# A change to a kernel

A Trainium2 kernel in Tile. Each change is traced through the code before it is run; then its result is given, and at the end why.

## The inputs

From the reference program:

~~~python
D_MODEL = 1024
BATCH = 1
SEQ = 256
DEPTH = 2
N_A_LAYERS = DEPTH // 2
N_B_LAYERS = DEPTH - N_A_LAYERS
DN_ALPHA = (2.0 * DEPTH) ** 0.25
DN_BETA = (8.0 * DEPTH) ** -0.25
LN_EPS = 1e-5
HEAD_NORM_EPS = 1e-6
MIX_WIDTH = D_MODEL
MEM_LEN = 256
MEM_HEADS = 4
MEM_HEAD_DIM = D_MODEL // 16
MEM_WIDTH = MEM_HEADS * MEM_HEAD_DIM
GLA_HEADS = 4
GLA_DV = (MIX_WIDTH - MEM_WIDTH) // GLA_HEADS
GLA_DK = GLA_DV // 2
GLA_GATE_RANK = 16
GLA_TAU = 16.0
GLA_CHUNK = 64
GLA_QK_WIDTH = GLA_HEADS * GLA_DK
GLA_V_WIDTH = GLA_HEADS * GLA_DV
DIL_PAIRS = ((128, 1), (512, 4), (2048, 16))
DIL_GROUPS = len(DIL_PAIRS)
DIL_SLOTS = 6
DIL_HEAD_DIM = (MIX_WIDTH - MEM_WIDTH) // DIL_SLOTS
DIL_BLOCK = 128
DIL_Q_WIDTH = DIL_GROUPS * DIL_SLOTS * DIL_HEAD_DIM
DIL_KV_WIDTH = DIL_SLOTS * DIL_HEAD_DIM
PEER_N_KEYS = 128
PEER_EXPERTS = PEER_N_KEYS * PEER_N_KEYS
PEER_HEADS = 8
PEER_TOPK = 16
PEER_QDIM = 256
PEER_HALF = PEER_QDIM // 2
PEER_TOKEN_BLOCK = 128
A_IN_WIDTH = A_M1
def setup_inputs(seed: int = 0) -> dict:
    key = jax.random.key(seed)
    ks = jax.random.split(key, 20)
    n = jax.random.normal
    D = D_MODEL
    return {
        'x': n(ks[0], (BATCH, SEQ, D), jnp.float32),
        'mem': n(ks[1], (BATCH, MEM_LEN, D), jnp.float32),
        'a_w_in': n(ks[2], (N_A_LAYERS, D, A_IN_WIDTH), jnp.float32) * D ** -0.5,
        'a_w_gate2': n(ks[3], (N_A_LAYERS, GLA_GATE_RANK, GLA_QK_WIDTH), jnp.float32) * GLA_GATE_RANK ** -0.5,
        'a_b_gate': 0.02 * n(ks[4], (N_A_LAYERS, GLA_QK_WIDTH), jnp.float32),
        'a_norm_g': 1.0 + 0.02 * n(ks[5], (N_A_LAYERS, GLA_V_WIDTH), jnp.float32),
        'b_w_in': n(ks[6], (N_B_LAYERS, D, B_IN_WIDTH), jnp.float32) * D ** -0.5,
        'shared_w_kv': n(ks[7], (D, 2 * DIL_KV_WIDTH), jnp.float32) * D ** -0.5,
        'w_mem_kv': n(ks[8], (DEPTH, D, 2 * MEM_WIDTH), jnp.float32) * D ** -0.5,
        'w_out': n(ks[9], (DEPTH, MIX_WIDTH, D), jnp.float32) * (MIX_WIDTH ** -0.5 * DN_BETA),
        'ln_mix_g': 1.0 + 0.02 * n(ks[10], (DEPTH, D), jnp.float32),
        'ln_mix_b': 0.02 * n(ks[11], (DEPTH, D), jnp.float32),
        'ln_ffn_g': 1.0 + 0.02 * n(ks[12], (DEPTH, D), jnp.float32),
        'ln_ffn_b': 0.02 * n(ks[13], (DEPTH, D), jnp.float32),
        'peer_w_q': n(ks[14], (DEPTH, D, PEER_HEADS * PEER_QDIM), jnp.float32) * D ** -0.5,
        'peer_sub_keys': n(ks[15], (DEPTH, 2, PEER_N_KEYS, PEER_HALF), jnp.float32) * PEER_HALF ** -0.5,
        'peer_u': n(ks[16], (DEPTH, PEER_EXPERTS, D), jnp.float32) * D ** -0.5,
        'peer_v': n(ks[17], (DEPTH, PEER_EXPERTS, D), jnp.float32) * (DN_BETA * PEER_HEADS ** -0.5),
    }
def setup_inputs(seed=0):
    import zlib
    import numpy as np
    out = dict(_drawn_inputs(seed))
    spreads = {}
    factors = {'a_b_gate': 8.0, 'a_norm_g': 22.514, 'mem': 2.753}
    for name, (base, spread) in spreads.items():
        noise = np.random.default_rng([zlib.crc32(name.encode()), seed]).standard_normal(out[name].shape)
        drawn = base * np.exp(spread * noise) if base else spread * noise
        out[name] = jnp.asarray(drawn.astype(out[name].dtype))
    for name, factor in factors.items():
        out[name] = (out[name] * factor).astype(out[name].dtype)
    return out
~~~

## The kernel

This version passes the check below. Parts that the changes do not touch are left out, as marked.

~~~python
import math
from contextlib import ExitStack
import concourse.bass as bass
import concourse.tile as tile
from concourse import mybir
from concourse.masks import make_identity
from concourse._compat import with_exitstack
F32 = mybir.dt.float32
F32R = mybir.dt.float32r
F16 = mybir.dt.float16
I32 = mybir.dt.int32
U32 = mybir.dt.uint32
AF = mybir.ActivationFunctionType
ALU = mybir.AluOpType
AX = mybir.AxisListType
PSUM = bass.MemoryType.PSUM
P = 128
D = 1024
T = 256
NT = 2
NC = 8
ALPHA = 4.0 ** 0.25
LN_EPS = 1e-5
HEAD_EPS = 1e-6
G_HEADS, G_DK, G_DV, G_RANK, G_CHUNK = 4, 96, 192, 16, 64
A_Q, A_K, A_V, A_R, A_G, A_M = 0, 384, 768, 1536, 2304, 2320
SLOTS = 6
HEADS, TOPK, KEYS = 8, 16, 128
CAND = 16 + 15 * 8
CH = 32
RAW, SPL = 3, 4
LOAD, SPLIT = 2, 3
LATE = 3
MS, GA, DE = 1, 1, 4
BETW = 2
WARM = (16, 5)
RT = 4
ABUF = 3
GSC = 2048.0
GS = 8
HEAD = 5
SLICE = 64
GHW = (1.14, 0.6, 0.6, 0.6)
class Trunk:
    def __init__(self, ctx, tc, args, out):
        self.ctx, self.tc, self.nc = ctx, tc, tc.nc
        self.a, self.out = args, out
        self.ev = []
        self.nw2 = self.nsplit = 0
        self.owed = []
        self.cons = ctx.enter_context(tc.tile_pool(name="cons", bufs=1))
        self.st = ctx.enter_context(tc.tile_pool(name="st", bufs=2))
        self.dr = ctx.enter_context(tc.tile_pool(name="dr", bufs=1, space=bass.MemoryType.DRAM))
    def do(self, f, *a):
        self.ev.append(("do", f, a, False, 0.0))
    def fill(self, weight, f, *a):
        self.ev.append(("do", f, a, True, weight))
    def free(self, k):
        self.ev.append(("free", k))
    def block(self, kind, src, use, part=0):
        self.ev.append(("blk", kind, src, use, part))
    def take(self):
        e, self.ev = self.ev, []
        return e
    @staticmethod
    def merge(main, side):
        whole = sum(e[4] for e in side)
        res, k, got = [], 0, 0.0
        for i, e in enumerate(main):
            res.append(e)
            while k < len(side) and got + side[k][4] / 2 <= (i + 1) * whole / len(main):
                got += side[k][4]
                res.append(side[k])
                k += 1
        return res + side[k:]
    @staticmethod
    def weave(main, plan):
        res, n = [], -1
        for e in main:
            res.append(e)
            if e[0] == "blk":
                n += 1
                for at, steps in plan:
                    if at == n:
                        res += steps
        return res
    def step(self, f, *a):
        return [("do", f, a, False, 0.0)]
    def drive(self, ev):
        blocks = [e for e in ev if e[0] == "blk"]
# ... lines 91 to 97 left out
        def load(upto):
            nonlocal loaded
            while loaded < min(len(loads), upto):
                raw[loaded] = self.load(loads[loaded][1], loads[loaded][2])
                loaded += 1
# ... lines 103 to 108 left out
        def splits(upto):
            nonlocal split
            while split < min(len(blocks), upto, caps[0] if caps else upto):
                load(unit[split] + 1)
                self.settle()
                done[split] = self.split(*blocks[split][1:3], raw[unit[split]], blocks[split][4])
                split += 1
        self.ahead = lambda: load(RAW)
        post, later = None, None
        for e in ev:
            if e[0] == "free":
# ... lines 120 to 124 left out
                continue
            if e[0] == "do":
                if not e[3]:
                    while post or later:
                        if later:
                            later()
                        later, post = (post() if post else None), None
                e[1](*e[2])
                continue
            self.settle()
            load(unit[at] + 1 + LOAD)
            splits(at + 1 + SPLIT)
            if later:
                later()
            later = post() if post else None
            post = e[3](*done.pop(at))
# ... lines 141 to 145 left out
    def settle(self):
        for f in self.owed:
            f()
        self.owed = []
    def load(self, kind, src):
        nc = self.nc
        r = self.st.tile([P, 2 * D], F32, name="raw", tag="raw", bufs=RAW)
# ... lines 153 to 172 left out
    def split(self, kind, src, r, part):
# ... lines 174 to 185 left out
        def lo(*a):
            if kind[1:] == "d":
                self.owed.append(lambda: nc.vector.tensor_tensor(*a))
            else:
                (nc.vector if vector else nc.gpsimd).tensor_tensor(*a)
        if kind[0] == "u":
            l = self.st.tile([P, 8, 4, 32], F32R, name="ul", tag="sl", bufs=SPL)
            h = self.st.tile([P, 8, 4, 32], F32R, name="uh", tag="sh", bufs=SPL)
            t = self.st.tile([P, 8, 4, 32], F32, name="ut", tag="ut", bufs=2)
            nc.vector.transpose(t, r.rearrange("p (j c q) -> p c j q", j=4, c=NC))
            nc.scalar.activation(h, t, AF.Copy)
            lo(l, t, h, ALU.subtract)
            return h.rearrange("p c j q -> p c (j q)"), l.rearrange("p c j q -> p c (j q)")
        h = self.st.tile([P, D], F32R, name="vh", tag="sh", bufs=SPL)
        l = self.st.tile([P, D], F32R, name="vl", tag="sl", bufs=SPL)
        if cols:
            h, l = (x[:, :NC * n].rearrange("p (c n) -> p c n", c=NC) for x in (h, l))
        nc.scalar.activation(h, r, AF.Copy)
        lo(l, r, h, ALU.subtract)
        return h, l
    def mm3(self, out, sh, sl, mh, ml, start, stop, skip=False):
        mm = self.nc.tensor.matmul
        mm(out, lhsT=sh, rhs=mh, start=start, stop=False, skip_group_check=skip)
        mm(out, lhsT=sh, rhs=ml, start=False, stop=False, skip_group_check=skip)
        mm(out, lhsT=sl, rhs=mh, start=False, stop=stop, skip_group_check=skip)
    def w(self, shape=None, name="w"):
        return self.pa.tile(shape or [P, 512], F32, name=name, tag="w", bufs=3 if self.wide else 4)
    def w2(self, shape=None, name="w2"):
        if "acc" in self.s:
            return self.w(shape, name)
        self.nw2 = (self.nw2 + 1) % 4
        if self.wide:
            return self.pa.tile(shape or [P, 512], F32, name=name, tag="acc%d" % (self.nw2 % 2), bufs=1)
        return self.pa.tile(shape or [P, 512], F32, name=name, tag="acc%d%d" % divmod(self.nw2, 2), bufs=1)
    def proj_t(self, x, src, kind="vc", evac=None, part=0, late=False):
        def use(wh, wl):
            xh, xl = x()
            ps = self.w(name="pt")[:wh.shape[2], :T]
            for c in range(NC):
                self.mm3(ps, wh[:, c], wl[:, c], xh[:, c], xl[:, c], c == 0, c == NC - 1)
            return lambda: evac(ps) if late else (evac(ps), None)[1]
        self.block(kind, src, use, part)
# ... lines 228 to 244 left out
    def consts(self):
        nc, c = self.nc, self.cons
        self.ident = c.tile([P, P], F32, name="ident")
        make_identity(nc, self.ident)
        self.ident16 = c.tile([P, P], F16, name="ident16")
        nc.vector.tensor_copy(self.ident16, self.ident)
        self.places = c.tile([P, TOPK, TOPK], F16, name="places")
        nc.gpsimd.iota(self.places, pattern=[[1, TOPK], [0, TOPK]], base=0, channel_multiplier=0,
                       allow_small_or_imprecise_dtypes=True)
        self.eps_ln = c.tile([P, 1], F32, name="eps_ln")
        nc.vector.memset(self.eps_ln, LN_EPS)
        self.eps_hd = c.tile([P, 1], F32, name="eps_hd")
        nc.vector.memset(self.eps_hd, HEAD_EPS)
        self.keysT = c.tile([P, 2, P], F32, name="keysT")
        self.kmT = c.tile([P, 2, T], F32, name="kmT")
        self.vm = c.tile([P, NT, 256], F32, name="vm")
        self.away = self.dr.tile([P, CH, T], F32, name="away")
        self.gates = self.dr.tile([T // GS, P, 3, GS * CH], F32, name="later")
        self.spill = [self.dr.tile([T, D], F32, name=f"spill{i}") for i in range(3)]
    def root(self, s, v, scale, eps):
        n = v.shape[1]
        self.nc.scalar.activation(s[:, n:2 * n], v, AF.Sqrt, bias=eps, scale=scale)
    def newton(self, out, s, v, scale, eps):
        nc, n = self.nc, v.shape[1]
        ve, t, y = (s[:, n * k:n * k + n] for k in range(3))
        nc.vector.tensor_scalar(ve, v, scale, eps, op0=ALU.mult, op1=ALU.add)
        nc.vector.reciprocal(y, t)
        if n == 1:
            nc.vector.tensor_scalar(t, y, ve, y, op0=ALU.mult, op1=ALU.mult)
        else:
            for k in range(n):
                c = slice(k, k + 1)
                nc.vector.tensor_scalar(t[:, c], y[:, c], ve[:, c], y[:, c], op0=ALU.mult, op1=ALU.mult)
        nc.vector.tensor_scalar(t, t, -0.5, 1.5, op0=ALU.mult, op1=ALU.add)
        for k in range(n):
            c = slice(k, k + 1)
            nc.vector.tensor_scalar(out[:, c], t[:, c], y[:, c], None, op0=ALU.mult)
    def pair(self, pool, tag):
        return (pool.tile([P, NC, T], F32R, name=tag + "h", tag=tag + "h", bufs=1),
                pool.tile([P, NC, T], F32R, name=tag + "l", tag=tag + "l", bufs=1))
    def transposed(self, dst, src, t):
        nc = self.nc
        h, l = dst
        ts = slice(P * t, P * t + P)
        for c in range(0, NC, 4):
            ps = self.w2([P, 4, P], name="tp")
            for k in range(4):
                nc.tensor.transpose(ps[:, k], src[:, P * (c + k):P * (c + k + 1)], self.ident)
            nc.scalar.activation(h[:, c:c + 4, ts], ps, AF.Copy)
            nc.vector.tensor_tensor(l[:, c:c + 4, ts], ps, h[:, c:c + 4, ts], ALU.subtract)
    def ln_load(self, g, b, n, tag):
# ... lines 296 to 299 left out
        else:
            r = s["ln"] = (s.pop("rows") if "rows" in s else
                           self.pl.tile([P, 7, D], F32, name="rows", tag=tag, bufs=3 if tag == "big" else 1))
# ... lines 303 to 307 left out
    def ln_parts(self, n, t):
        v = D if n == 1 else 256 * (2 if t == 0 else 3)
        return slice(0, v), slice(v, D)
    def ln_sums(self, n, t):
# ... lines 312 to 314 left out
        mv = s["mv", t] = self.cons.tile([P, 8], F32, name="mv", tag="mv", bufs=2)
        nm = mv[:, 2:3]
        for k in range(2):
            z = x[:, 512 * k:512 * k + 512]
            nc.vector.scalar_tensor_tensor(z, z, ALPHA, s["acc"][t][k], op0=ALU.mult, op1=ALU.add,
                                           accum_out=mv[:, k:k + 1])
        nc.vector.tensor_scalar(nm, mv[:, 0:1], mv[:, 1:2], -1.0 / D, op0=ALU.add, op1=ALU.mult)
        nc.scalar.activation(s["squares"], x, AF.Square, bias=nm, accum_out=mv[:, 3:4])
        self.root(mv[:, 5:8], mv[:, 3:4], 1.0 / D, self.eps_ln)
        v = self.ln_parts(n, t)[0]
        nc.vector.scalar_tensor_tensor(y[:, v], x[:, v], nm, r[:, 0, v], op0=ALU.add, op1=ALU.mult)
    def ln_side(self, n, t):
        nc, r, nm = self.nc, self.s["ln"], self.s["mv", t][:, 2:3]
        x, y, w = r[:, 2 + t], r[:, 4 + t], self.ln_parts(n, t)[1]
        nc.scalar.activation(y[:, w], x[:, w], AF.Identity, bias=nm)
        nc.gpsimd.tensor_tensor(y[:, w], y[:, w], r[:, 0, w], ALU.mult)
    def ln_root(self, n, t):
        nc, mv = self.nc, self.s["mv", t]
        rs = mv[:, 4:5]
        self.newton(rs, mv[:, 5:8], mv[:, 3:4], 1.0 / D, LN_EPS)
        y, w = self.s["ln"][:, 4 + t], self.ln_parts(n, t)[1]
        if n != 1:
            nc.scalar.activation(y[:, w], y[:, w], AF.Copy, scale=rs)
    def ln_norm(self, n, t):
        nc, s = self.nc, self.s
# ... lines 340 to 342 left out
        if n % 2:
            if n != 1:
                nc.gpsimd.tensor_tensor(x[:, w], y[:, w], b[:, w], ALU.add)
            for p in [slice(0, 512), slice(512, v.stop)] if n == 3 and t else [v]:
                nc.vector.scalar_tensor_tensor(x[:, p], y[:, p], rs, b[:, p], op0=ALU.mult, op1=ALU.add)
            return
        x = x.rearrange("p (c i q) -> p i c q", c=8, q=32)
        for k in range(4):
            yk, bk = (a[:, 256 * k:256 * k + 256].rearrange("p (c q) -> p c q", q=32) for a in (y, b))
            if 256 * k < v.stop:
                nc.vector.scalar_tensor_tensor(x[:, k], yk, rs, bk, op0=ALU.mult, op1=ALU.add)
            else:
                nc.gpsimd.tensor_tensor(x[:, k], yk, bk, ALU.add)
    def warm(self, n):
        ps, h = self.w(name="warm"), self.s["catT"][0]
        for k in range(n):
            self.nc.tensor.matmul(ps, lhsT=h[:, 0, :P], rhs=h[:, 0:2], start=True, stop=True)
    def ln_turn(self, n, t):
        r = self.s["ln"]
        if t == 0:
            self.xT = self.pair(self.cons, "xT")
        self.transposed(self.xT, r[:, 2 + t], t)
    def ln_out(self, n, t):
        nc, r = self.nc, self.s["ln"]
        y = r[:, 2 + t]
        if n % 2 == 0:
            y = r[:, 4 + t]
            nc.scalar.activation(y.rearrange("p (i c q) -> p c i q", c=8, q=32),
                                 r[:, 2 + t].rearrange("p (c i q) -> p c i q", c=8, q=32), AF.Copy)
        for w in ([slice(0, 512), slice(512, D)] if n == 3 and t else [slice(0, D)]):
            (nc.sync if n == 3 else nc.scalar).dma_start(out=(self.out[0] if n == 3 else self.spill[n])[P * t:P * t + P, w], in_=y[:, w])
    def finish(self, n, between=None):
        self.do(self.ln_sums, n, 0)
        if n != 1:
            self.do(self.ln_side, n, 0)
        self.do(self.ln_root, n, 0)
        self.do(lambda: [f() for f in self.s.pop("late")])
        if n % 2 == 0:
            self.do(self.warm, WARM[0])
        self.do(self.ln_sums, n, 1)
        self.do(self.ln_norm, n, 0)
        if n != 1:
            self.do(self.ln_side, n, 1)
        if n == 3:
            self.do(self.ln_out, n, 0)
        self.do(self.ln_root, n, 1)
        self.do(self.ln_norm, n, 1)
        self.do(self.s.pop, "acc")
        if n < 3:
            turns = [("do", self.ln_turn, (n, t), False, 0.0) for t in range(NT)]
            if between:
                head = self.take()
                between()
                self.ev = head + self.weave(self.take(), [(BETW, turns)])
            else:
                self.ev += turns[:1]
                self.do(self.warm, WARM[1])
                self.free(1)
                self.ev += turns[1:]
                self.free(2)
            self.do(self.ln_out, n, 0)
        self.do(self.ln_out, n, 1)
    def acc(self):
        if self.wide:
            both = [self.pa.tile([P, 2, 512], F32, name=f"acc{t}", tag=f"acc{t}", bufs=1) for t in range(NT)]
            return [[a[:, k] for k in range(2)] for a in both]
        return [[self.pa.tile([P, 512], F32, name=f"acc{t}{k}", tag=f"acc{t}{k}", bufs=1)
                 for k in range(2)] for t in range(NT)]
    def row_blocks(self, lhs, src, i, n, part=0, kind="v"):
        mm = self.nc.tensor.matmul
        first, last = i == 0, i == n - 1
        def tile(ah, al, vh, vl, t):
            acc = self.s["acc"][t]
            steps = [(a, v, k, st, sp)
                     for a, v, st, sp in ((ah, vh, first, False), (ah, vl, False, False), (al, vh, False, last))
                     for k in range(2)]
            if last:
                steps.sort(key=lambda e: e[2])
            for a, v, k, st, sp in steps:
                mm(acc[k], lhsT=a[:, P * t:P * t + P], rhs=v[:, 512 * k:512 * k + 512], start=st, stop=sp)
        def use(vh, vl):
            ah, al = lhs()
            tile(ah, al, vh, vl, 0)
            if i == n - LATE:
                one = self.cons.tile([P, 1], F32, name="one", tag="one", bufs=1)
                self.nc.scalar.activation(one, self.eps_ln, AF.Sqrt)
            if i < n - LATE:
                tile(ah, al, vh, vl, 1)
            else:
                self.s.setdefault("late", []).append(lambda: tile(ah, al, vh, vl, 1))
        self.block(kind, src, use, part)
    def mem_start(self, x, pair):
        s = self.s
        s["memT"] = pair
        for t in range(NT):
            self.transposed(pair, x[:, t], t)
    def mem_turn(self, x, dst):
        nc = self.nc
        self.s["memT"] = dst
        for t in range(NT):
            for c in range(0, NC, 4):
                ps = self.w2([P, 4, P], name="tp")
                for k in range(4):
                    nc.tensor.transpose(ps[:, k], x[:, t, P * (c + k):P * (c + k + 1)], self.ident)
                nc.scalar.activation(dst[:, c:c + 4, P * t:P * t + P], ps, AF.Copy)
    def mem_kv(self, l):
        nc, s = self.nc, self.s
        W = self.a["w_mem_kv"][l]
        for j in range(2):
            self.proj_t(lambda: s["memT"], W[:, :256], kind="vq", part=j,
                        evac=lambda ps, j=j: nc.scalar.activation(self.kmT[:, j], ps, AF.Copy))
        self.proj_n(lambda: s["memT"], W[:, 256:512],
                    lambda t, ps: nc.scalar.activation(self.vm[:, t], ps, AF.Copy))
    def mem_kv_plain(self, l):
        nc, s, mm = self.nc, self.s, self.nc.tensor.matmul
        W, hold = self.a["w_mem_kv"][l], {}
        def use_k(j, r):
            ps = self.w(name="pt")[:, :T]
            for c in range(NC):
                mm(ps, lhsT=r[:, c], rhs=s["memT"][:, c], start=c == 0, stop=c == NC - 1)
            return lambda: (nc.scalar.activation(self.kmT[:, j], ps, AF.Copy), None)[1]
        def use_v(part, r):
            for t in range(NT):
                if part == 0:
                    hold[t] = self.w(name="pn")
                for c in range(4):
                    k = 4 * part + c
                    mm(hold[t][:, :256], lhsT=s["memT"][:, k, P * t:P * t + P], rhs=r[:, c],
                       start=k == 0, stop=k == NC - 1)
            if part:
                return lambda: ([nc.scalar.activation(self.vm[:, t], hold[t][:, :256], AF.Copy)
                                 for t in range(NT)], None)[1]
        for j in range(2):
            self.block("fq", W[:, :256], lambda r, _, j=j: use_k(j, r), j)
        for part in range(2):
            self.block("fn", W[:, 256:512], lambda r, _, part=part: use_v(part, r), part)
    def mem_q(self, W):
        nc, s = self.nc, self.s
        def evac(j, ps):
            if j == 0:
                s["qmT"] = self.pl.tile([P, 2, T], F32, name="qmT")
            nc.scalar.activation(s["qmT"][:, j], ps, AF.Copy)
        for j in range(2):
            self.proj_t(lambda: self.xT, W, kind="vq", part=j, evac=lambda ps, j=j: evac(j, ps))
    def mem_attn(self, at):
        nc, s = self.nc, self.s
        def softmax(h):
# ... lines 490 to 496 left out
            mx = pl.tile([P, 3, NT], F32, name="mmx", tag="mmx", bufs=2)
            nc.vector.tensor_reduce(mx[:, 0], sc, AX.X, ALU.max, negate=True)
            nc.vector.tensor_scalar(mx[:, 0], mx[:, 0], 0.125, None, op0=ALU.mult)
            p = pl.tile([P, NT, T], F32, name="mp", tag="mp", bufs=4)
# ... lines 501 to 507 left out
        def turn(h):
            p = s.pop(("mp", h))
            pt = self.w2([P, NT, T], name="mpt")
            for m in range(NT):
                for t in range(NT):
                    nc.tensor.transpose(pt[:, m, P * t:P * t + P], p[:, t, P * m:P * m + P], self.ident)
            pT = s["mpT", h] = self.pl.tile([P, NT, T], F32, name="mpT", tag="mpT", bufs=2)
            nc.scalar.activation(pT, pt, AF.Copy)
        def mix(j):
            po = self.w2(name="mo")
            for h in (2 * j, 2 * j + 1):
                pT = s.pop(("mpT", h))
                b = 64 * (h % 2)
                for m in range(NT):
                    nc.tensor.matmul(po[b:b + 64, :T], lhsT=self.vm[:, m, 64 * h:64 * h + 64], rhs=pT[:, m],
                                     start=m == 0, stop=m == 1)
            self.to_cat(6 + j, po[:, :T])
# ... lines 525 to 527 left out
    def cat(self):
        s = self.s
        if "catT" not in s:
            s["catT"] = self.pair(self.pl, "mcT")
        return s["catT"]
    def to_cat(self, c, src):
        nc = self.nc
        h, l = self.cat()
        nc.scalar.activation(h[:, c], src, AF.Copy)
        nc.vector.tensor_tensor(l[:, c], src, h[:, c], ALU.subtract)
    def keys(self, l):
        nc = self.nc
        sk = self.pl.tile([P, 2, P], F32, name="sk")
        nc.sync.dma_start(out=sk, in_=self.a["peer_sub_keys"][l].rearrange("p n e -> n p e"))
        ps = self.w2([P, 2, P], name="kt")
        for p in range(2):
            nc.tensor.transpose(ps[:, p], sk[:, p], self.ident)
        nc.scalar.activation(self.keysT, ps, AF.Copy)
    def w_out(self, l):
        s, a = self.s, self.a
        def start():
            s["acc"] = self.acc()
            self.ln_load(a["ln_mix_g"][l], a["ln_mix_b"][l], 2 * l, "rows")
        self.do(start)
        for i, c in enumerate((6, 7, 0, 1, 2, 3, 4, 5)):
            self.row_blocks(lambda c=c: (s["catT"][0][:, c], s["catT"][1][:, c]),
                            a["w_out"][l, P * (c - i % 2):P * (c - i % 2) + 2 * P], i, NC, i % 2)
    def layer_a(self):
        nc, s, a = self.nc, self.s, self.a
        W = a["a_w_in"][0]
        xT = lambda: self.xT
        H = G_HEADS
        def start():
            pl = self.pl
            r = s["x"] = pl.tile([P, 6, D], F32, name="rows")
# ... lines 563 to 566 left out
            s["w2"] = pl.tile([G_RANK, 384], F32, name="w2")
            nc.sync.dma_start(out=s["w2"], in_=a["a_w_gate2"][0])
            s["bg"] = pl.tile([1, 384], F32, name="bg")
            nc.sync.dma_start(out=s["bg"], in_=a["a_b_gate"])
            s["one"] = pl.tile([1, P], F32, name="one")
            nc.vector.memset(s["one"], 1.0)
            tri = s["tri"] = pl.tile([P, P], F32, name="tri")
# ... lines 574 to 580 left out
            s["gT"] = pl.tile([G_RANK, T], F32, name="gT")
            s["cum"] = pl.tile([G_DK, H, T], F32, name="cum")
            for n in ("ep", "em", "ee"):
                s[n] = pl.tile([G_DK, H, T], F32, name=n)
            s["ken"] = pl.tile([P, NT, H, G_DK], F32, name="ken")
            s["vv"] = pl.tile([P, NT, 768], F32, name="vv")
            s["rr"] = pl.tile([P, NT, 768], F32, name="rr")
            s["o"] = pl.tile([P, NT, 768], F32, name="o")
            s["at"] = pl.tile([P, NT, H, P], F32, name="at")
            s["S"] = pl.tile([G_DK, H, 3, G_DV], F32, name="S")
            s["L"] = pl.tile([P, NT, 384], F32, name="L")
            s["ng"] = pl.tile([P, 768], F32, name="ng")
        self.do(start)
        def more():
            for t in range(NT):
                nc.sync.dma_start(out=s["x"][:, 4 + t], in_=a["mem"][0, P * t:P * t + P])
        def norm_g():
            nc.sync.dma_start(out=s["ng"], in_=a["a_norm_g"][0].unsqueeze(0).to_broadcast([P, 768]))
        self.proj_t(xT, W[:, A_G:A_G + G_RANK], evac=lambda ps: nc.scalar.activation(s["gT"], ps, AF.Copy))
        def gate():
            e = self.pl.tile([P, NT, 384], F32, name="lse")
            ps = [self.w2(name="gp")[:, :384] for t in range(NT)]
            for t in range(NT):
                nc.tensor.matmul(ps[t], lhsT=s["gT"][:, P * t:P * t + P], rhs=s["w2"], start=True, stop=False)
                nc.tensor.matmul(ps[t], lhsT=s["one"], rhs=s["bg"], start=False, stop=True)
                nc.scalar.activation(e[:, t], ps[t], AF.Abs)
            nc.scalar.activation(e, e, AF.Exp, scale=-1.0)
            nc.scalar.activation(e, e, AF.Ln, bias=1.0)
            for t in range(NT):
                nc.vector.scalar_tensor_tensor(s["L"][:, t], ps[t], 0.0, e[:, t], op0=ALU.min, op1=ALU.subtract)
        def decay():
# ... lines 612 to 627 left out
            dec = s["dec"] = self.pl.tile([G_DK, 4 * H], F32, name="dec")
            nc.vector.tensor_copy(dec.unsqueeze(2),
                                  s["ep"].rearrange("p h (n c) -> p (h n) c", c=G_CHUNK)[:, :, G_CHUNK - 1:])
        def qk(h, ps, is_q):
            if is_q:
                nc.vector.scalar_tensor_tensor(s["ep"][:, h], ps, G_DK ** -0.5, s["ep"][:, h],
                                               op0=ALU.mult, op1=ALU.mult)
            else:
                nc.vector.tensor_tensor(s["ee"][:, h], ps, s["ee"][:, h], ALU.mult)
                nc.vector.tensor_tensor(s["em"][:, h], ps, s["em"][:, h], ALU.mult)
# ... lines 638 to 647 left out
        def attn(t):
            ps = self.w2([P, H, P], name="ga")
            for h in range(H):
                nc.tensor.matmul(ps[:, h], lhsT=s["em"][:, h, P * t:P * t + P],
                                 rhs=s["ep"][:, h, P * t:P * t + P], start=True, stop=True)
            nc.gpsimd.memset(s["at"][:, t], 0.0)
            for h in range(H):
                nc.vector.copy_predicated(s["at"][:, t, h], s["tri"].bitcast(U32), ps[:, h])
        def ken(t):
            ps = self.w2(name="kn")[:, :384].rearrange("p (h k) -> p h k", h=H)
            for h in range(H):
                nc.tensor.transpose(ps[:, h], s["ee"][:, h, P * t:P * t + P], self.ident[:G_DK, :G_DK])
            nc.scalar.activation(s["ken"][:, t], ps, AF.Copy)
# ... lines 661 to 677 left out
        def outs(t, h2):
# ... lines 679 to 690 left out
            ss = self.pl.tile([P, 5, 2], F32, name="ss", tag="ss", bufs=2)
# ... lines 692 to 700 left out
        def mixT(c):
            ps = self.w2(name="mx")
            for t in range(NT):
                nc.tensor.transpose(ps[:, P * t:P * t + P], s["o"][:, t, P * c:P * c + P], self.ident)
            self.to_cat(c, ps[:, :T])
        def silu(t, ps, j):
            r = s["rr"][:, t, 256 * j:256 * j + 256]
            nc.scalar.activation(r, ps, AF.Silu)
            nc.gpsimd.tensor_tensor(r, r, s["ng"][:, 256 * j:256 * j + 256], ALU.mult)
# ... lines 710 to 720 left out
        ev = self.weave(self.take(), plan)
        self.finish(0)
        return ev + self.take()
    def layer_b(self):
        nc, s, a = self.nc, self.s, self.a
        W, KV = a["b_w_in"][0], a["shared_w_kv"]
        xT = lambda: self.xT
        def masks(t):
            pl, n = self.pl, P * (t + 1)
            m = s["mask", t] = pl.tile([P, 3, n], F32, name=f"mask{t}")
            d = pl.tile([P, T], I32, name="mi", tag="mi", bufs=2)[:, :n]
            nc.gpsimd.iota(d, pattern=[[-1, n]], base=P * t, channel_multiplier=1)
            nc.gpsimd.memset(m[:, 0], 0.0)
            nc.gpsimd.affine_select(out=m[:, 0], in_=m[:, 0], pattern=[[1, n]],
                                    compare_op=ALU.is_ge, fill=-1e30, base=P - P * t, channel_multiplier=-1)
            for g, dil in ((1, 4), (2, 16)):
                r = pl.tile([P, T], I32, name="mr", tag="mr", bufs=2)[:, :n]
                nc.vector.tensor_scalar(r, d, dil - 1, None, op0=ALU.bitwise_and)
                nc.vector.tensor_scalar(m[:, g], r, 0, -1e30, op0=ALU.not_equal, op1=ALU.mult)
        def causal(t):
            m, n = s["mask", t], P * (t + 1)
            for g in range(3):
                nc.gpsimd.affine_select(out=m[:, g], in_=m[:, g], pattern=[[-1, n]],
                                        compare_op=ALU.is_ge, fill=-1e30, base=P * t, channel_multiplier=1)
        def start():
            pl = self.pl
            s["kT"] = pl.tile([P, SLOTS, T], F32, name="kT")
            s["vv"] = pl.tile([P, NT, 768], F32, name="vv")
# ... lines 749 to 756 left out
        def q_evac(j, g, ps):
            if g == 0:
                s["q", j] = self.pl.tile([P, 3, T], F32, name="qs", tag="qs", bufs=3)
            nc.scalar.activation(s["q", j][:, g], ps, AF.Copy)
        def scores(j, t):
            pl = self.pl
            if "rows" not in s and "acc" not in s:
                s["rows"] = pl.tile([P, 7, D], F32, name="rows")
# ... lines 765 to 774 left out
            sm = pl.tile([P, 3, T], F32, name="sm", tag="sm", bufs=3)
            sm = sm.rearrange("p g s -> p (g s)")[:, :3 * n].rearrange("p (g s) -> p g s", g=3)
            mx = pl.tile([P, 6], F32, name="dmx", tag="dmx", bufs=3)
            for i, (ps, g0, g1) in enumerate(groups):
                for g in range(g0, g1):
                    nc.tensor.matmul(ps[:, g - g0, :n], lhsT=q[:, g, P * t:P * t + P], rhs=s["kT"][:, j, :n],
                                     start=True, stop=True)
                nc.vector.tensor_tensor_reduce(
                    out=sm[:, g0:g1], in0=ps, in1=s["mask", t][:, g0:g1], scale=1.0, scalar=-3e38,
# ... lines 784 to 786 left out
            scale = P ** -0.5
            nc.vector.tensor_scalar(mx[:, 2:3], mx[:, 0:1], -scale, None, op0=ALU.mult)
            nc.scalar.activation(sm, sm, AF.Exp, bias=mx[:, 2:3], scale=scale, accum_out=mx[:, 3:4])
            nc.vector.reciprocal(mx[:, 4:5], mx[:, 3:4])
            nc.vector.tensor_tensor(sm[:, 0], sm[:, 0], sm[:, 1], ALU.add)
            nc.vector.tensor_tensor(sm[:, 0], sm[:, 0], sm[:, 2], ALU.add)
            nc.scalar.activation(sm[:, 0], sm[:, 0], AF.Copy, scale=mx[:, 4:5])
            s["p", j, t] = sm[:, 0]
        def turn(j):
            ps = self.w2([P, 3, P], name="dt")
            p0, p1 = s.pop(("p", j, 0)), s.pop(("p", j, 1))
            nc.tensor.transpose(ps[:, 0], p0, self.ident)
            for k in range(2):
                nc.tensor.transpose(ps[:, 1 + k], p1[:, P * k:P * k + P], self.ident)
            pT = s["pT", j] = self.pl.tile([P, 3, P], F32, name="dpT", tag="dpT", bufs=2)
            nc.scalar.activation(pT, ps, AF.Copy)
        def mix(j):
            pT = s.pop(("pT", j))
            po = self.w2(name="do")
            v = lambda k: s["vv"][:, k, P * j:P * j + P]
            nc.tensor.matmul(po[:, 0:P], lhsT=v(0), rhs=pT[:, 0], start=True, stop=True)
            nc.tensor.matmul(po[:, P:T], lhsT=v(0), rhs=pT[:, 1], start=True, stop=False)
            nc.tensor.matmul(po[:, P:T], lhsT=v(1), rhs=pT[:, 2], start=False, stop=True)
            self.to_cat(j, po[:, :T])
        for j in range(SLOTS):
# ... lines 812 to 822 left out
        ev = self.weave(self.take(), plan)
        self.finish(2)
        return ev + self.take()
    def peer(self, l):
        nc, s, a = self.nc, self.s, self.a
        U, V = a["peer_u"][l], a["peer_v"][l]
        Wq = a["peer_w_q"][l]
        def start():
            pl = self.pl
            big = pl.tile([P, CH * T], F32, name="scr", tag="big", bufs=3)
# ... lines 833 to 836 left out
            s["gates"] = self.pa.tile([P, 4, T], F16, name="gates")
            s["io"] = pl.tile([P, P, 2], F16, name="io")
            nc.gpsimd.iota(s["io"], pattern=[[1, P], [0, 2]], base=0, channel_multiplier=0,
                           allow_small_or_imprecise_dtypes=True)
            ra = big[:, 6144:7168].rearrange("p (a b) -> p a b", a=4)
            rb = big[:, 7168:7936].rearrange("p (a b) -> p a b", a=6)
            v16 = lambda x: x.rearrange("p (k i) -> p k i", i=16)
            s["r"] = {"tv": v16(ra[:, 0]), "ti": v16(ra[:, 1]).bitcast(U32), "tf": v16(ra[:, 2]),
                      "ij": ra[:, 3].rearrange("p (a h k) -> p a h k", a=2, h=8).bitcast(U32),
                      "bv": v16(rb[:, 0]), "bj": v16(rb[:, 1]).bitcast(U32),
                      "w": rb[:, 2:4].rearrange("p a (h k) -> p a h k", h=8),
                      "g": rb[:, 4:6].rearrange("p a b -> p (a b)").bitcast(F16).rearrange("p (a h k) -> p a h k", a=4, h=8),
                      "at": big[:, 7936:8064].bitcast(F16).rearrange("p (a h k) -> p a h k", a=2, h=HEADS),
                      "n": big[:, 8064:8080].rearrange("p (a h) -> p a h", a=2)}
        self.do(start)
        def q_evac(k, ps):
            qT = self.pl.tile([P, 3, T], F32, name="qT", tag="ah", bufs=ABUF)[:, 0]
            nc.scalar.activation(qT, ps, AF.Copy)
            def late():
                sp = self.w2([P, NT, P], name="sp")
                for t in range(NT):
                    nc.tensor.matmul(sp[:, t], lhsT=qT[:, P * t:P * t + P], rhs=self.keysT[:, k % 2],
                                     start=True, stop=True)
                nc.scalar.activation(s["sc"][:, :, k], sp, AF.Copy)
            return late
        for k in range(2 * HEADS):
            j = P * (k // 2 * 2)
            self.proj_t(lambda: self.xT, Wq[:, j:j + 2 * P], kind="vp",
                        evac=lambda ps, k=k: q_evac(k, ps), part=k % 2, late=True)
        e_q = self.take()
        def top(group, n):
            for vals, idx, x in group:
                if n == 2:
                    nc.vector.match_replace(x, vals[:, 0:8], x, -3e38)
                    continue
                o = slice(8, 16) if n > 2 else slice(0, 8)
                if n in (0, 3):
                    nc.vector.max(vals[:, o], x)
                else:
                    nc.vector.max_index(idx[:, o], vals[:, o], x)
        def route1(t, k, n):
            r = s["r"]
            top([(r["tv"][:, j], r["ti"][:, j], s["sc"][:, t, j]) for j in (k, k + 1)], n)
        def route2(t):
            r = s["r"]
            nc.vector.tensor_copy(r["tf"], r["ti"])
            tv = r["tv"].rearrange("p (h a) i -> p h a i", a=2)
            c = s["cand"]
            nc.vector.tensor_tensor(c[:, :, :16], tv[:, :, 0, 0:1].to_broadcast([P, 8, 16]), tv[:, :, 1], ALU.add)
            nc.vector.tensor_tensor(c[:, :, 16:].rearrange("p h (i j) -> p h i j", j=8),
                                    tv[:, :, 0, 1:].unsqueeze(3).to_broadcast([P, 8, 15, 8]),
                                    tv[:, :, 1, :8].unsqueeze(2).to_broadcast([P, 8, 15, 8]), ALU.add)
        def route3(t, h, n):
            r = s["r"]
            top([(r["bv"][:, j], r["bj"][:, j], s["cand"][:, j]) for j in (h, h + 1)], n)
        def route4(t):
            r = s["r"]
            w, bv, ij = r["w"], r["bv"], r["ij"]
            nc.vector.tensor_tensor(w[:, 0], bv, bv[:, :, 0:1].to_broadcast([P, 8, 16]), ALU.subtract)
            nc.scalar.activation(w[:, 0], w[:, 0], AF.Exp)
            nc.vector.tensor_scalar(ij[:, 0], r["bj"], 3, None, op0=ALU.logical_shift_right)
            nc.vector.tensor_scalar(ij[:, 1], r["bj"], 7, None, op0=ALU.bitwise_and)
            nc.vector.tensor_scalar(r["at"][:, 0], ij[:, 0], 1.0, 0.0, op0=ALU.subtract, op1=ALU.max)
            nc.vector.tensor_scalar(w[:, 1], ij[:, 0], 1.0, 8.0, op0=ALU.is_equal, op1=ALU.mult)
            nc.vector.tensor_tensor(r["at"][:, 1], w[:, 1], ij[:, 1], ALU.add)
        def spread(p, h):
            tf = s["r"]["tf"].rearrange("p (h a) i -> p h a i", a=2)
            nc.scalar.activation(s["idx"][:, p, h:h + 4], tf[:, h:h + 4, p].unsqueeze(3).to_broadcast([P, 4, 16, 16]),
                                 AF.Copy)
        def route5(t, p, k):
            r = s["r"]
# ... lines 908 to 911 left out
            elif k == 1:
                nc.vector.tensor_tensor(look, look, s["idx"][:, p], ALU.mult)
            elif k == 2:
                nc.vector.tensor_tensor(look[:, :, :8], look[:, :, :8], look[:, :, 8:], ALU.add)
# ... lines 916 to 919 left out
        def route6(t):
            r = s["r"]
            w, n = r["w"], r["n"]
            nc.vector.tensor_reduce(n[:, 0], w[:, 0], AX.X, ALU.add)
            nc.vector.reciprocal(n[:, 1], n[:, 0])
            nc.vector.tensor_tensor(w[:, 0], w[:, 0], n[:, 1].unsqueeze(2).to_broadcast([P, 8, 16]), ALU.mult)
            nc.scalar.activation(r["g"][:, 0], w[:, 0], AF.Copy, scale=GSC)
            nc.vector.scalar_tensor_tensor(r["g"][:, 1], w[:, 0], GSC, r["g"][:, 0], op0=ALU.mult, op1=ALU.subtract)
        def route7(t):
            g = s["r"]["g"]
            for k in range(4):
                nc.tensor.transpose(s["gates"][:, k, P * t:P * t + P], g[:, k].rearrange("p a b -> p (a b)"),
                                    self.ident16)
        def behind(t):
            self.fill(0.2, route7, t)
# ... lines 935 to 954 left out
        def away(k, hp):
            e = self.pl.tile([P, 2, T], F32, name="hs", tag="ah", bufs=ABUF)
            nc.scalar.activation(e, hp, AF.Gelu)
            nc.scalar.dma_start(out=self.away[:, k - 1:k + 1], in_=e)
        def back():
            g = s["gh", 3] = self.pl.tile([P, CH, T], F32, name="gh3", tag="big", bufs=3)
            for k in range(0, CH, 8):
                nc.scalar.dma_start(out=g[:, k:k + 8], in_=self.away[:, k:k + 8])
        def h_use(i, uh, ul):
            c, k = divmod(i, CH)
            if k == 0 and c < 3:
                s["gh", c] = self.pl.tile([P, CH, T], F32, name=f"gh{c}", tag="big", bufs=3)
# ... lines 967 to 972 left out
            if i % 2:
                hp = s["hp"]
                if c < 3:
                    return lambda: (nc.scalar.activation(s["gh", c][:, k - 1:k + 1], hp, AF.Gelu), None)[1]
                return lambda: away(k, hp)
        e_h = []
        for c in range(4):
            for k in range(CH):
                i = CH * c + k
                j = P * (i // 2 * 2)
                self.block("ud" if c > 1 and i % 8 == 3 else "u", U[j:j + 2 * P], lambda h, l2, i=i: h_use(i, h, l2), i % 2)
            e_h.append(self.take())
        n2 = GS // 2
        def g_hot(t0, k):
            g = s["gates"][:, :, t0:t0 + GS].rearrange("p k (u t) -> p k u t", t=2)
            io = s["io"][:, None, :, :].to_broadcast([P, n2, P, 2])
            def of(k):
                return g[:, k].unsqueeze(2).to_broadcast([P, n2, P, 2])
            if k == 0:
                ob = self.pl.tile([P, n2, P, 2], F16, name="ob", tag="ob", bufs=2)
                nc.vector.tensor_tensor(ob, of(3), io, ALU.is_equal)
                s["hot", t0] = ob, self.pl.tile([P, 2, n2, P, 2], F16, name="oa", tag="oa", bufs=2)
                return
            oa = s["hot", t0][1]
            if k == 1:
                nc.vector.tensor_tensor(oa[:, 0], of(2), io, ALU.is_equal)
            else:
                nc.vector.tensor_tensor(oa[:, 3 - k], of(3 - k), oa[:, 0], ALU.mult)
        def g_sum(t0):
            ob, oa = s.pop(("hot", t0))
            ps = self.w2([P, GS, P], name="gg")
            for k in range(GS):
                u, v = divmod(k, 2)
                for j in range(2):
                    nc.tensor.matmul(ps[:, k], lhsT=ob[:, u, :, v], rhs=oa[:, j, u, :, v], start=j == 0, stop=j == 1)
            s["gg", t0] = ps
        def g_mul(t0):
            ps = s.pop(("gg", t0))
            e = self.pl.tile([P, 3, GS, CH], F32, name="gs", tag="ah", bufs=ABUF)
            gh = s["gh", 0][:, :, t0:t0 + GS]
            nc.vector.tensor_tensor(gh, gh, ps[:, :, :CH].rearrange("p t a -> p a t"), ALU.mult)
            nc.scalar.activation(e, ps[:, :, CH:].rearrange("p t (c a) -> p c t a", c=3), AF.Copy)
            nc.scalar.dma_start(out=self.gates[t0 // GS], in_=e.rearrange("p c t a -> p c (t a)"))
        def g_back(c, u):
            n = SLICE // GS
            g = self.cons.tile([P, n, GS * CH], F32, name="back", tag="xTl" if u % 2 else "xTh", bufs=1)
            s["back", u] = g
            nc.scalar.dma_start(out=g, in_=self.gates[n * u:n * u + n, :, c - 1].rearrange("g p x -> p g x"))
        def g_late(c, u, k):
            g = s["back", u].rearrange("p g (t a) -> p a g t", a=CH)[:, :, 4 * k:4 * k + 4]
            t0 = SLICE * u + 32 * k
            gh = s["gh", c][:, :, t0:t0 + 32].rearrange("p a (g t) -> p a g t", t=GS)
            nc.vector.tensor_tensor(gh, gh, g, ALU.mult)
        def fills(*f):
            return [("do", f[0], f[1:], True, 0.0)]
        plan = []
        for n in range(T // GS):
            t0, b = GS * n, 2 * n - HEAD
            plan.append((b, fills(g_hot, t0, 0) + fills(g_hot, t0, 1)))
            plan.append((b + 1, (fills(g_mul, t0 - GS) if n else []) + fills(g_hot, t0, 2) + fills(g_hot, t0, 3)
                         + fills(g_sum, t0)))
        plan.append((T // GS * 2 - HEAD + 1, fills(g_mul, T - GS)))
        e_b = []
        pieces = [(c, u) for c in (1, 2, 3) for u in range(T // SLICE)]
        for n, (c, u) in enumerate(pieces):
            if n < 2:
                self.fill(1.0, g_back, c, u)
            if n == 1:
                self.fill(3.0, lambda: None)
            if n == 0:
                continue
            for k in range(SLICE // 32):
                self.fill(1.0, g_late, *pieces[n - 1], k)
            self.fill(1.0, lambda: None)
            if n + 1 < len(pieces):
                self.fill(1.0, g_back, *pieces[n + 1])
            if u == 0:
                e_b.append(self.take())
        for k in range(SLICE // 32):
            self.fill(1.0, g_late, *pieces[-1], k)
        self.fill(3.0, lambda: None)
        e_b.append(self.take())
        def a_split(i):
            c, k = divmod(i, CH)
            if i == 0:
                s["acc"] = self.acc()
            if l == 0 and i == 3 * CH + 6:
                self.mem_turn(*s.pop("mem"))
            if l == 0 and i == 3 * CH + 2:
                x = self.st.tile([P, 2 * D], F32, name="memx", tag="raw", bufs=RAW)
                x = x.rearrange("p (t d) -> p t d", t=NT)
                nc.sync.dma_start(out=x, in_=a["mem"][0].rearrange("(t p) d -> p t d", p=P))
                s["mem"] = x, self.pl.tile([P, NC, T], F32, name="memT1", tag="big", bufs=3)
            if i == 3 * CH:
                self.ln_load(a["ln_ffn_g"][l], a["ln_ffn_b"][l], 2 * l + 1, "big")
            g = s["gh", c][:, k:k + 2]
            h = self.pl.tile([P, 2, T], F32R, name="ah", tag="ah", bufs=ABUF)
            lo = self.st.tile([P, 4, T], F32R, name="al", tag="ut", bufs=2)[:, :2]
            nc.scalar.activation(h, g, AF.Copy, scale=1.0 / GSC)
            nc.vector.scalar_tensor_tensor(lo, g, 1.0 / GSC, h, op0=ALU.mult, op1=ALU.subtract)
            for n in range(2):
                s["a", i + n] = (h[:, n], lo[:, n])
        e_v = []
        for c in range(4):
            for k in range(CH):
                i = CH * c + k
                if k == 0:
                    self.fill(0.5, a_split, i)
                if k % 2 and k + 1 < CH:
                    self.fill(0.5, a_split, i + 1)
                j = P * (i // 2 * 2)
                self.row_blocks(lambda i=i: s.pop(("a", i)), V[j:j + 2 * P], i, 128, i % 2,
                                "vd" if i % 4 else "v")
            e_v.append(self.take())
        ev = e_q[:9] + self.merge(e_q[9:] + e_h[0] + e_h[1], e_r)
        ev += e_h[2] + e_h[3]
        n = sum(e[0] == "blk" for e in ev) - 2 * CH
        ev = self.weave(ev, [(n + at, steps) for at, steps in plan])
        ev += e_v[0][:2] + self.merge(e_v[0][2:-4], e_b[0]) + e_v[0][-4:]
        ev += [("do", back, (), True, 0.0)] + self.merge(e_v[1][:-4], e_b[1]) + e_v[1][-4:]
        ev += self.merge(e_v[2][:-4], e_b[2]) + e_v[2][-4:] + e_v[3]
        self.finish(2 * l + 1, (lambda: self.mem_kv_plain(1)) if l == 0 else None)
        return ev + self.take()
    def phase(self, name, ev):
        hold = {}
        def enter():
            hold["cm"] = self.tc.tile_pool(name=name, bufs=1, reuse_waits="tile")
            self.pl = hold["cm"].__enter__()
            self.wide = name[0] == "p" and name[1:].isdigit()
            hold["ps"] = self.tc.tile_pool(name="s" + name, bufs=1, space=PSUM, reuse_waits="tile")
            self.pa = hold["ps"].__enter__()
        def leave():
            hold["ps"].__exit__(None, None, None)
            hold["cm"].__exit__(None, None, None)
            self.s.clear()
        return [("do", enter, (), False, 0.0)] + ev + [("do", leave, (), False, 0.0)]
    def build(self):
        self.s = {}
        ev = [("do", self.consts, (), False, 0.0)]
        for p in ("a", "p0", "b", "p1"):
            if p == "a":
                ev += self.phase("pha", self.layer_a())
            elif p == "b":
                ev += self.phase("phb", self.layer_b())
            else:
                ev += self.phase(p, self.peer(int(p[1])))
        with self.tc.manual_schedule():
            self.drive(ev)
@with_exitstack
def trunk(ctx: ExitStack, tc: tile.TileContext, out: bass.AP, **args):
    Trunk(ctx, tc, args, out).build()
_INS = ['x', 'mem', 'a_w_in', 'a_w_gate2', 'a_b_gate', 'a_norm_g', 'b_w_in', 'shared_w_kv', 'w_mem_kv', 'w_out',
        'ln_mix_g', 'ln_mix_b', 'ln_ffn_g', 'ln_ffn_b', 'peer_w_q', 'peer_sub_keys', 'peer_u', 'peer_v']
_OUTS = [((1, 256, 1024), 'float32')]
def kernel(**inputs):
# ... lines 1128 to 1134 left out
    for name in _INS:
        a = _np.ascontiguousarray(inputs[name])
        arrays[f"in_{name}_dram"] = a
        args[name] = nc.dram_tensor(f"in_{name}_dram", a.shape, _mybir.dt.from_np(a.dtype),
                                    kind="ExternalInput").ap()
    for i, (shape, dtype) in enumerate(_OUTS):
        dt = _mybir.dt.from_np(_np.dtype(dtype))
        args["out"] = nc.dram_tensor(f"out_{i}_dram", shape, dt, kind="ExternalOutput").ap()
# ... lines 1143 to 1148 left out
~~~

## The check

Each version is built for the chip and then run in the instruction-level simulator with its race detector on. The run must end, and the outputs must be finite and agree with the reference within bounds. A version can fail by a data race, a semaphore race, a deadlock, NaN or inf, wrong values, a read of memory that it has not written, or a refusal by the build. The simulator fills memory that was never written with NaN and refuses most reads of bytes that still belong to an earlier tile. Tile gives a tile its slot at its first write; tiles of one tag take their slots in the order in which the code first writes them, while other ready work may be reordered; a deadlock over slots is found when the kernel is built.

## Change 1, to the kernel above

~~~diff
--- before.py
+++ after.py
@@ -38,7 +38,7 @@
 ABUF = 3
 GSC = 2048.0
 GS = 8
-HEAD = 5
+HEAD = 3
 SLICE = 64
 GHW = (1.14, 0.6, 0.6, 0.6)
 class Trunk:
@@ -259,7 +259,7 @@
         self.kmT = c.tile([P, 2, T], F32, name="kmT")
         self.vm = c.tile([P, NT, 256], F32, name="vm")
         self.away = self.dr.tile([P, CH, T], F32, name="away")
-        self.gates = self.dr.tile([T // GS, P, 3, GS * CH], F32, name="later")
+        self.gates = self.dr.tile([T // GS, P, 2, CH * GS], F32, name="later")
         self.spill = [self.dr.tile([T, D], F32, name=f"spill{i}") for i in range(3)]
     def root(self, s, v, scale, eps):
         n = v.shape[1]
@@ -850,7 +850,7 @@
                       "n": big[:, 8064:8080].rearrange("p (a h) -> p a h", a=2)}
         self.do(start)
         def q_evac(k, ps):
-            qT = self.pl.tile([P, 3, T], F32, name="qT", tag="ah", bufs=ABUF)[:, 0]
+            qT = self.pl.tile([P, 2, T], F32, name="qT", tag="ah", bufs=ABUF)[:, 0]
             nc.scalar.activation(qT, ps, AF.Copy)
             def late():
                 sp = self.w2([P, NT, P], name="sp")
@@ -1008,18 +1008,19 @@
             s["gg", t0] = ps
         def g_mul(t0):
             ps = s.pop(("gg", t0))
-            e = self.pl.tile([P, 3, GS, CH], F32, name="gs", tag="ah", bufs=ABUF)
-            gh = s["gh", 0][:, :, t0:t0 + GS]
-            nc.vector.tensor_tensor(gh, gh, ps[:, :, :CH].rearrange("p t a -> p a t"), ALU.mult)
-            nc.scalar.activation(e, ps[:, :, CH:].rearrange("p t (c a) -> p c t a", c=3), AF.Copy)
-            nc.scalar.dma_start(out=self.gates[t0 // GS], in_=e.rearrange("p c t a -> p c (t a)"))
+            e = self.pl.tile([P, 2, CH, GS], F32, name="gs", tag="ah", bufs=ABUF)
+            for c in range(2):
+                gh = s["gh", c][:, :, t0:t0 + GS]
+                nc.vector.tensor_tensor(gh, gh, ps[:, :, CH * c:CH * c + CH].rearrange("p t a -> p a t"), ALU.mult)
+            nc.scalar.activation(e, ps[:, :, 2 * CH:].rearrange("p t (c a) -> p c a t", c=2), AF.Copy)
+            nc.scalar.dma_start(out=self.gates[t0 // GS], in_=e.rearrange("p c a t -> p c (a t)"))
         def g_back(c, u):
             n = SLICE // GS
             g = self.cons.tile([P, n, GS * CH], F32, name="back", tag="xTl" if u % 2 else "xTh", bufs=1)
             s["back", u] = g
-            nc.scalar.dma_start(out=g, in_=self.gates[n * u:n * u + n, :, c - 1].rearrange("g p x -> p g x"))
+            nc.scalar.dma_start(out=g, in_=self.gates[n * u:n * u + n, :, c - 2].rearrange("g p x -> p g x"))
         def g_late(c, u, k):
-            g = s["back", u].rearrange("p g (t a) -> p a g t", a=CH)[:, :, 4 * k:4 * k + 4]
+            g = s["back", u].rearrange("p g (a t) -> p a g t", a=CH)[:, :, 4 * k:4 * k + 4]
             t0 = SLICE * u + 32 * k
             gh = s["gh", c][:, :, t0:t0 + 32].rearrange("p a (g t) -> p a g t", t=GS)
             nc.vector.tensor_tensor(gh, gh, g, ALU.mult)
@@ -1033,7 +1034,7 @@
                          + fills(g_sum, t0)))
         plan.append((T // GS * 2 - HEAD + 1, fills(g_mul, T - GS)))
         e_b = []
-        pieces = [(c, u) for c in (1, 2, 3) for u in range(T // SLICE)]
+        pieces = [(c, u) for c in (2, 3) for u in range(T // SLICE)]
         for n, (c, u) in enumerate(pieces):
             if n < 2:
                 self.fill(1.0, g_back, c, u)
@@ -1088,9 +1089,8 @@
         ev += e_h[2] + e_h[3]
         n = sum(e[0] == "blk" for e in ev) - 2 * CH
         ev = self.weave(ev, [(n + at, steps) for at, steps in plan])
-        ev += e_v[0][:2] + self.merge(e_v[0][2:-4], e_b[0]) + e_v[0][-4:]
-        ev += [("do", back, (), True, 0.0)] + self.merge(e_v[1][:-4], e_b[1]) + e_v[1][-4:]
-        ev += self.merge(e_v[2][:-4], e_b[2]) + e_v[2][-4:] + e_v[3]
+        ev += e_v[0][:2] + self.merge(e_v[0][2:] + [("do", back, (), True, 0.0)] + e_v[1][:-4], e_b[0]) + e_v[1][-4:]
+        ev += self.merge(e_v[2][:-4], e_b[1]) + e_v[2][-4:] + e_v[3]
         self.finish(2 * l + 1, (lambda: self.mem_kv_plain(1)) if l == 0 else None)
         return ev + self.take()
     def phase(self, name, ev):
~~~

### Trace

1. The hunks in order.
- `HEAD` goes from 5 to 3, so every `plan` position moves two blocks later.
- DRAM tile `later` goes from `[32, P, 3, 256]` to `[32, P, 2, 256]`.
- `qT` on tag `ah` shrinks from 3·T to 2·T floats.
- `g_mul`: `e` becomes `[P, 2, CH, GS]` on tag `ah`. The product is now taken for `gh` 0 and 1, and columns 64 to 127 of `ps` go to DRAM in (a t) order.
- `g_back` indexes `c - 2`; `g_late` unpacks (a t).
- `pieces` drops chunk 1.
- The assembly of `ev` uses two `e_b` lists, and `back` moves into a merged main list.

2. Is `gh` 1 complete before `g_mul` touches it? `n` counts all blocks less 64, so `n+0` is the first block of chunk 2. With HEAD = 3:
- Trip 0 has b = -3: `g_hot(0,0)` and `g_hot(0,1)` follow block n-3; `g_hot(0,2)`, `g_hot(0,3)` and `g_sum(0)` follow block n-2.
- Trip 1 has b = -1, so `g_mul(0)` follows block n+0.

The last Gelu of `gh` 1 is the lambda returned by `h_use` for i = 63, block n-1. At block n+0 `drive` runs `later = post() if post else None`, which emits that Gelu, and only then `post = e[3](*done.pop(at))`. The woven step comes after the block. All of rows 0 to 31 of `gh` 1 are therefore written by earlier instructions, and Tile orders the VectorE read behind the ScalarE write. The margin is zero blocks, but the order holds.

3. Middle and last trips. Trip 16 has b = 29: hots for t0 = 128 after n+29, and after n+30 `g_mul(120)`, then `g_sum(128)`. Trip 31 has b = 59: `g_sum(248)` after n+60. The closing `g_mul(248)` sits at 64 - 3 + 1 = 62, and the woven list has blocks up to n+63. No step falls off the end, where `weave` would have dropped it. The first `a_split(0)` comes after block n+63, so `s["acc"] = self.acc()` takes tags `acc0` and `acc1` after their last `gg` reader has been emitted.

4. Are the routed gates there when `g_hot` reads them? `e_r` is merged inside the list ending with `e_h[1]`, and the first hot now runs later than before. Part of the `e_r` construction is left out, but its move relative to the hots is only in the safe direction.

5. PSUM in `g_mul`. `ps` is `[P, 8, 128]` F32, 4 KiB, two banks, alternating between the two `acc` tags. VectorE reads `ps[:, :, 0:32]`, then `ps[:, :, 32:64]`; each instruction has one PSUM input, which the Trainium skill's PSUM page permits (two would not be). ScalarE reads the rest of the same banks. Simultaneous reads would collide, but these are accesses to one tile by two engines, which Tile serialises by bank. `g_sum(t0+8)` follows `g_mul(t0)` and takes the other tag.

6. Shapes. `ps[:, :, 64:]` is 8 by 64; `"p t (c a) -> p c a t"`, c=2 gives [P,2,32,8], equal to `e`. The DMA source becomes [P,2,256], equal to `self.gates[t0 // GS]`. For `g_back`, `self.gates[8u:8u+8, :, c-2]` with c in {2,3} gives indices 0 and 1, in bounds, and lands in `[P, 8, 256]`. `g_late` unpacks (a t) with a=32, t=8, to [P,32,4,8] after slicing groups 4k to 4k+3. `gh` from t0 = 64u + 32k gives [P,32,4,8]. Group 8u+4k starts at token 64u+32k, so tokens agree. Write order (a t) and read order (a t) agree, and c index 0 holds columns 64 to 95, which is chunk 2.

7. Could a chunk be scaled twice or not at all? Chunks 0 and 1 are multiplied in `g_mul`. `pieces` is (2,0)…(2,3),(3,0)…(3,3), so 2 and 3 are multiplied once each in `g_late`. All four carry the factor GSC, which `a_split` removes.

8. The split of `e_b`. n=0 emits `g_back(2,0)`. n=1: `g_back(2,1)`, lates of (2,0), `g_back(2,2)`. n=2: lates of (2,1), `g_back(2,3)`. n=3: lates of (2,2), `g_back(3,0)`. n=4: lates of (2,3), `g_back(3,1)`, and u == 0 closes `e_b[0]`. n=5 to 7 and the tail put all lates of chunk 3 in `e_b[1]`. There are exactly two lists, and the code indexes 0 and 1.

9. Slots of `back`. (2,2) takes `xTh` after the lates of (2,0); (3,0) takes it after those of (2,2); (3,1) takes `xTl` after those of (2,3). The key `("back", u)` is overwritten only after its earlier readers were emitted, so neither a stale lookup nor a waiting cycle appears. The first `g_back` is merged after `e_v[0][:2]`, behind every h block that could use `xT`.

10. Are the lates ahead of the consumers? `merge` returns `res + side[k:]`, so all of `e_b[0]` precedes `e_v[1][-4:]`, while `a_split(64)` is the first event of `e_v[2]`. `e_b[1]` precedes `e_v[2][-4:]`, and `a_split(96)` opens `e_v[3]`. `a_split(32)` at the head of `e_v[1]` needs only `g_mul`, finished at n+62.

11. `back` and tag `big`. The printed order is scr, gh0, gh1, gh2, gh3 with three slots, so `gh3` takes gh0's slot. `back` stands after all of `e_v[0]`, whose last split is `a_split(30)`. Every reader of gh0 is earlier; the ScalarE-queue DMA waits only on earlier work. The side steps mixed around `back` are chunk 2 lates and backs, none of which names `s["gh", 3]`; its first late is in `e_b[1]`. The final `away` write for i = 127 is emitted at block `e_v[0][0]`'s successor blocks at the latest, as `post` at the next block.

12. Correction to the wording of step 11: block 0 of the V part is itself the block that runs that `post`, so the write precedes everything in the merged list, `back` included. The DRAM write and read go through a tracked tile.

13. Tag `ah`. `e` is 2·32·8·4 = 2048 bytes, `hs` and `ah` are 2·256·4 = 2048, `qT` is 2048. Each slot shrinks from 3072, so space is released. `qT` uses only `[:, 0]`.

14. Hidden lines: parts of `drive`, `h_use`, `start` and the `e_r` build are left out; the verdict does not lean on them beyond the printed `post` sequence.

15. Weighing. No fault was met. The riskiest new access is `g_mul(0)` on `s["gh", 1]`, closed by `later = post() if post else None` in block n+0 ahead of the woven step. The forecast is that the version passes.

Verdict before the run: it passes the check (chance of passing: 91 in 100).

### Result

The version passed the check. It also gave the right result on a Trainium2 chip.

## Why change 1 passed

A near version read memory that it had not written, or went out of bounds:

~~~text
RuntimeError: Attempt to read data for sbuf tensor gh1_3477 (id: 337) accessed memory that's potentially conflicting with
  - o_151 (line 588, id: 32)
~~~

From that version to this one:

~~~diff
--- before.py
+++ after.py
@@ -39,5 +39,5 @@
 GSC = 2048.0
 GS = 8
-HEAD = 5
+HEAD = 3
 SLICE = 64
 GHW = (1.14, 0.6, 0.6, 0.6)
~~~

The riskiest place is the first read of chunk 1. `g_mul` now multiplies both `s["gh", 0]` and `s["gh", 1]`, all 32 rows of each.

With 16 query blocks and 128 h blocks, 144 in all, n = 144 - 64 = 80, the first block of chunk 2. The last Gelu of chunk 1 (rows 30 and 31) is the lambda returned at i = 63, block n-1. `drive` emits it at block n+0 through `later = post() if post else None`. With `HEAD = 3`, trip 1 has b = -1, so `g_mul(0)` is woven after block n+0, just behind that Gelu. Tile then orders the read behind the write.

With `HEAD = 5`, b = -3 and `g_mul(0)` follows block n-2. There only the Gelus up to i = 61 (rows 28 and 29) have been emitted, so rows 30 and 31 of `gh1` still hold older bytes. The near version's message names `gh1_3477` against `o_151`, an earlier tile, which fits exactly this read. `HEAD = 4` would put `g_mul(0)` after n-1, one block short (not run).

The kernel before the change used `HEAD = 5` safely because its `g_mul` touched only `s["gh", 0]`; chunk 1 waited for `g_late`. The deciding rule, that a tile must be written in emission order before it is read, comes from the code and the message.

The trace in hindsight. The forecast was right. Step 2 decided it: it placed `g_mul(0)` after block n+0, found the last Gelu emitted in that same block, and named the margin as zero blocks. The near version confirms that margin matters. Steps 3 and 5 to 10 recount correctly: 62 for the closing `g_mul`, two `e_b` lists, 2048 bytes per `ah` slot in step 13. Step 11's loose placing of the final `away` write was settled by step 12. Step 4 rests on the left-out construction of `e_r`, and step 14 admits the hidden parts of `drive` and `h_use`. The simulator pass settles those doubts for the simulator; the separately reported chip run gave the right result.

To carry over. When a woven step starts touching a further chunk of a tile, find the block at which the deferred evacuation of that chunk's last rows is emitted, and check that the first woven read comes after it.
